# A change to a kernel

A Trainium2 kernel in raw Bass. Each change is traced through the code before it is run; then its result is given, and at the end why.

## The inputs

From the reference program:

~~~python
D_MODEL = 1024
BATCH = 1
SEQ = 256
DEPTH = 2
N_A_LAYERS = DEPTH // 2
N_B_LAYERS = DEPTH - N_A_LAYERS
MIX_W = D_MODEL
MEM_LEN = 256
MEM_HEADS = 4
MEM_HEAD_DIM = 64
MEM_W = MEM_HEADS * MEM_HEAD_DIM
SEQ_MIX_W = MIX_W - MEM_W
HGRN_EXPAND = 128
HGRN_HEADS = SEQ_MIX_W // HGRN_EXPAND
HGRN_DK = HGRN_EXPAND
HGRN_DV = SEQ_MIX_W // HGRN_HEADS
HGRN_CHUNK = 64
SB_HEAD_DIM = 64
SB_HEADS = SEQ_MIX_W // SB_HEAD_DIM
SB_BLOCK = 128
A_IN_W = 4 * SEQ_MIX_W + MEM_W
B_IN_W = SEQ_MIX_W + MEM_W
N_GROUPS = 4
EXPERTS_PER_GROUP = 4
N_EXPERTS = N_GROUPS * EXPERTS_PER_GROUP
TOP_K_IN_GROUP = 2
D_EXPERT = 256
DEEPNORM_ALPHA = (2 * DEPTH) ** 0.25
DEEPNORM_BETA = (8 * DEPTH) ** -0.25
LN_EPS = 1e-5
RMS_EPS = 1e-6
DEPTH_2 = 1
N_MIXERS = 2
N_ATTN_LAYERS = (DEPTH_2 + N_MIXERS - 1) // N_MIXERS
N_SSM_LAYERS = DEPTH_2 // N_MIXERS
ATTN_HEAD_DIM = 64
ATTN_HEADS = D_MODEL // ATTN_HEAD_DIM
Q_BLOCK = 128
SSM_EXPAND = 2
SSM_D_INNER = SSM_EXPAND * D_MODEL
SSM_HEAD_DIM = 64
def setup_inputs(seed=0):
    out = dict(first_inputs(seed))
    for name, value in second_inputs(seed + 1).items():
        if name != "x":
            out[name + "_2"] = value
    return out
def setup_inputs(seed=0):
    import zlib
    import numpy as np
    out = dict(_drawn_inputs(seed))
    spreads = {}
    factors = {'mem': 3.185,
     'a_gnorm': 8.0,
     'w_mem_kv': 3.141,
     'b_group': 8.0,
     'b_router': 8.0,
     'ln_mix_b_2': 2.844,
     'ffn_conv_b_2': 8.0,
     'ln_ffn_b_2': 2.956,
     'ple_b_gate_2': 24.108}
    for name, (base, spread) in spreads.items():
        noise = np.random.default_rng([zlib.crc32(name.encode()), seed]).standard_normal(out[name].shape)
        drawn = base * np.exp(spread * noise) if base else spread * noise
        out[name] = __import__('jax').numpy.asarray(drawn.astype(out[name].dtype))
    for name, factor in factors.items():
        out[name] = (out[name] * factor).astype(out[name].dtype)
    return out
~~~

## The kernel

This version passes the check below. Parts that the changes do not touch are left out, as marked.

~~~python
import math
from contextlib import ExitStack
import concourse.bass as bass
from concourse import mybir
F32 = mybir.dt.float32
F32R = mybir.dt.float32r
I32 = mybir.dt.int32
I8 = mybir.dt.int8
ALU = mybir.AluOpType
ACT = mybir.ActivationFunctionType
AX = mybir.AxisListType.X
P = 128
D = 1024
T = 256
TB = T // P
# ... lines 16 to 21 left out
GROUPS = 4
PAIRS = GROUPS // 2
# ... lines 24 to 27 left out
ALPHA = 4 ** 0.25
# ... lines 29 to 35 left out
RING = 4
# ... lines 37 to 43 left out
AT = {}
_at = 0
for _name, _k in _sizes:
    AT[_name] = _at
    _at += _k
HALVES = _at
GROUP_ORDER = [("G", 0, 0), ("G", 0, 1), ("G", 1, 0), ("G", 1, 1), ("G", 2, 0), ("G", 2, 1), ("D", 0, 0),
# ... lines 51 to 53 left out
PER_G = len(GROUP_ORDER)
START = 1
GATE_TILES = [(0, 0, 512), (0, 512, 512), (1, 0, 512), (1, 512, 256), (1, 768, 256)]
GATE_BANK = [0, 1, 2, 3, 5]
SETS = {"x": 0, "mem": 2, "O0": 4, "L1": 6, "L3": 10, "p": 14, "L4": 15, "L5": 19}
# ... lines 59 to 90 left out
def drained_by(name, who):
    upto = _order[:_order.index(name) + 1]
# ... lines 93 to 95 left out
    last = {}
# ... lines 97 to 100 left out
class Tally:
    def __init__(self, eng, sem):
        self.eng, self.sem, self.n, self.dyn = eng, sem, 0, None
    def did(self, ins):
        ins.then_inc(self.sem, 1)
        self.n += 1
        return ins
    def settle(self, but=0):
        n = self.n - but
        self.eng.wait_ge(self.sem, n if self.dyn is None else self.dyn + n)
    def link(self, ins):
        self.did(ins)
        self.settle()
    def enter(self, i, per):
        self.dyn, self.at, self.per = i * per, self.n, per
# ... lines 116 to 122 stand in the diff
            return ctx.enter_context(nc.sbuf_tensor(name, shape, dt))
        sems = {}
        def sem(name):
            if name not in sems:
                sems[name] = ctx.enter_context(nc.semaphore(name))
            return sems[name]
        raw = sb("raw", [P, RING, HALF])
        w_hi = sb("w_hi", [P, RING, HALF], F32R)
# ... lines 131 to 135 left out
        gain = sb("gain", [P, 2, D])
        mt_hi = sb("mt_hi", [P, KC, T], F32R)
        mt_lo = sb("mt_lo", [P, KC, T], F32R)
        perm = sb("perm", [P, TB, 2 * P], F32R)
# ... lines 140 to 146 left out
        zeros_r = sb("zeros_r", [P, P], F32R)
        ones = sb("ones", [P, P])
        neg_ones = sb("neg_ones", [P, P])
        before = sb("before", [P, P])
        upto = sb("upto", [P, P])
# ... lines 152 to 154 left out
        slot_no = sb("slot_no", [P, P])
# ... lines 156 to 176 left out
        rt = sb("rt", [P, 228])
        load_max = sb("load_max", [P, 1], I32)
        slot_gate = sb("slot_gate", [P, 2, 4])
        arena = sb("arena", [P, 9216])
        psum = ctx.enter_context(nc.psum_tensor("psum", [P, 8, 512], F32))
# ... lines 182 to 201 left out
        raw_in = [sem(f"raw_in{i}") for i in range(RING)]
        mem_in, small_in, gain_in = sem("mem_in"), sem("small_in"), sem("gain_in")
# ... lines 204 to 208 left out
        half_used = sem("half_used")
# ... lines 210 to 218 left out
        def _(sp):
# ... lines 220 to 238 left out
            def put(make):
                nonlocal h
                if h >= RING:
                    sp.wait_ge(lo_split, h - RING + 1)
                send(h % RING, make(raw[:, h % RING, :]))
                h += 1
            def experts(layer):
# ... lines 246 to 250 left out
                with sp.Fori(0, GROUPS) as g:
                    for n, (kind, j, half) in enumerate(GROUP_ORDER):
                        sp.wait_ge(lo_split, g * PER_G + (h + n - RING + 1))
# ... lines 254 to 263 left out
            def gains(g, b, n):
                if n:
                    sp.wait_ge(ln_done, 4 * n)
                for i, v in enumerate((g, b)):
                    sp.dma_start(gain[:, i, :], v.rearrange("(o d) -> o d", o=1).to_broadcast([P, D]))\
                        .then_inc(gain_in, 16)
# ... lines 270 to 276 left out
            sp.nop().then_inc(raw_in[0], 16)
# ... lines 278 to 290 left out
            for layer in range(2):
# ... lines 292 to 303 left out
                else:
                    for half in range(2):
                        for j in range(2):
                            put(tm(a["w_o"][0], 512 * j, half))
                    put(fm(a["w_mem_kv"][1], 0))
# ... lines 309 to 315 stand in the diff
                for half in range(2):
                    put(tm(wc, 2 * D + 512 * j, half))
            for j in range(4):
                put(fm(wc, 256 * j))
                put(fm(wc, D + 256 * j))
# ... lines 321 to 346 left out
        r_g = rt[:, 40:48].rearrange("p (b e) -> p b e", b=2)
        r_eq = rt[:, 48:56]
        r_cum = rt[:, 56:64]
        r_og = rt[:, 64:72].rearrange("p (b e) -> p b e", b=2)
        r_t16 = rt[:, 72:104].rearrange("p (b g e) -> p b g e", b=2, g=4)
        r_e = rt[:, 104:112].rearrange("p (b e) -> p b e", b=2)
        r_o1 = rt[:, 112:120].rearrange("p (b e) -> p b e", b=2)
        r_o2 = rt[:, 120:128].rearrange("p (b e) -> p b e", b=2)
# ... lines 355 to 364 stand in the diff
            pool.memset(zeros_r[:].bitcast(F32), 0.0).then_inc(sem("zeros_set"), 1)
            pool.memset(ident[:], 0.0)
# ... lines 367 to 369 left out
            pool.memset(upto[:], 1.0)
# ... lines 371 to 377 left out
            def keep(tile, op, fill, base, step, mult, n=P):
                own.did(pool.affine_select(out=tile, in_=tile, compare_op=op, fill=fill, base=base,
                                           pattern=[[step, n]], channel_multiplier=mult))
            keep(ident[:], ALU.not_equal, 1.0, 0, -1, 1)
            keep(before[:], ALU.is_gt, 0.0, 0, 1, -1)
            keep(upto[:], ALU.is_ge, 0.0, 0, 1, -1)
            keep(neg_from[:], ALU.is_ge, 0.0, 0, -1, 1)
            keep(bias_sb[:], ALU.is_gt, NEG, 0, 1, -1)
# ... lines 386 to 392 stand in the diff
            for i, L in enumerate(LEVELS):
                up = level_mask[:, i, :].rearrange("p (b u t) -> p b u t", u=2, t=L)[:, :, 1, :]
                nb = P // (2 * L)
                own.link(pool.memset(up, 1))
                own.link(pool.affine_select(out=up, in_=up, compare_op=ALU.is_ge, fill=0.0, base=0,
                                            pattern=[[-2 * L, nb], [0, L]], channel_multiplier=1))
                own.link(pool.affine_select(out=up, in_=up, compare_op=ALU.is_ge, fill=0.0, base=L - 1,
                                            pattern=[[2 * L, nb], [0, L]], channel_multiplier=-1))
            dg = level_mask[:, len(LEVELS), :]
            own.link(pool.memset(dg, 1))
            own.link(pool.affine_select(out=dg, in_=dg, compare_op=ALU.is_equal, fill=0.0, base=0,
                                        pattern=[[-1, P]], channel_multiplier=1))
            own.link(pool.memset(ar(6144, 1536), 0.0))
            pool.nop().then_inc(consts, 1)
# ... lines 407 to 416 left out
            pool.nop().then_inc(sem("r_sums_in"), 1)
# ... lines 418 to 489 left out
        def of_group(i, q, n, per):
            return i * (2 * per) + (q * per + n)
# ... lines 492 to 507 left out
        def _(pe):
            def mm(o, l, r, start, stop, skip=False):
                return pe.matmul(o, l, r, start=start, stop=stop, skip_group_check=skip)
# ... lines 511 to 525 left out
            def fm_products(h, bank, xh, xl, s=None, after=nothing):
# ... lines 527 to 530 left out
                for n, (c, k) in enumerate(order):
# ... lines 532 to 539 left out
                    if n == 2 * KC - 1:
                        last.then_inc(half_used, 1)
# ... lines 542 to 546 left out
            def tm256_block(name, b, xh, xl, after=nothing, ks=range(KC)):
# ... lines 548 to 550 left out
                for k in ks:
# ... lines 552 to 555 left out
                    if (b, k) == (1, KC - 1):
                        last.then_inc(half_used, 1)
                    after((KC * b + k + 1) / (2 * KC))
            def tm_half(h, half, banks, xh, xl, after=nothing):
                pe.wait_ge(lo_split, h + 1)
                wh, wl = (w_half(h, w).rearrange("p (k n) -> p k n", k=4) for w in (w_hi, w_lo))
                for b in range(TB):
                    for kk in range(4):
# ... lines 564 to 567 left out
                        if (b, kk) == (1, 3):
                            last.then_inc(half_used, 1)
                        after((4 * b + kk + 1) / 8)
            def tm_block(h, half, b, bank, xh, xl):
# ... lines 572 to 578 left out
                if b:
                    last.then_inc(half_used, 1)
# ... lines 581 to 599 left out
            def keep_busy(n, bank):
                for _ in range(n):
                    mm(psum[:, bank, :], zeros_r[:], zeros_r[:].rearrange("p (o n) -> p o n", o=1)
                       .to_broadcast([P, 4, P]), True, True)
# ... lines 604 to 711 left out
            def project(s):
                base = AT["O0"]
# ... lines 714 to 729 left out
            def project_chunks(layer, ks, b, js=(0, 1)):
                taken, chunks = (sem("b_taken"), B_CHUNK) if layer == 1 else (sem("fox_taken"), list(range(KC)))
                order = O_ROWS[layer][0] + O_ROWS[layer][1]
                for j in js:
                    for k in ks:
# ... lines 735 to 744 left out
                        if b and kk == 3:
                            last.then_inc(half_used, 1)
# ... lines 747 to 784 left out
            def start_sums(c):
                for b in range(TB):
                    for i, x in enumerate((x_hi, x_lo)):
                        mm(psum[:, 2 * b + c, :], ident_r[:], x[:, b, 512 * c:512 * c + 512], i == 0, False, skip=True)
            def experts(layer):
                s = {n: sem(f"{n}{layer}") for n in MOE_SEMS}
                base = AT[f"E{layer}"]
                zeros_row = zeros_r[:].rearrange("p (o n) -> p o n", o=1).to_broadcast([P, 4, P])
# ... lines 793 to 800 left out
                def between(share):
# ... lines 802 to 808 left out
                if layer == 0:
                    fm_half("MK1", mt_hi, mt_lo, None, between)
                else:
                    turn_raw(1, 1)
                    keep_busy(3, 0)
# ... lines 814 to 820 stand in the diff
                    pe.wait_ge(s["perm_ready"], i + 1)
                    for q in range(2):
                        for b in range(TB):
                            last = pe.transpose(psum[:, 6, T * q + P * b:T * q + P * b + P],
                                                perm[:, b, P * q:P * q + P].bitcast(F32), ident[:])
# ... lines 826 to 845 left out
                def gates_of(i):
# ... lines 847 to 849 left out
                    for q in range(2):
                        for b in range(TB):
                            last = mm(psum[:, 7, 4 * q:4 * q + 4], perm[:, b, P * q:P * q + P].bitcast(F32),
                                      r_gate[:, b, bass.ds(i * 2 + q, 1), :].rearrange("p a e -> p (a e)"),
                                      b == 0, b == 1)
# ... lines 855 to 869 stand in the diff
                        pe.wait_ge(s["y_lo"], of_group(i, q, n + 1, 2))
                        for b in range(TB):
                            for y in (mt_hi, mt_lo):
                                mm(psum[:, 2 * b + n, :], perm_t[:, q, P * b:P * b + P],
                                   y[:, 4 * n:4 * n + 4, P * q:P * q + P], False, False, skip=True)
                def group(i, q, dense):
                    nb = TB if dense else 1
# ... lines 877 to 879 left out
                    def gate_up(j):
                        if j == 3 or j == 2 and dense:
                            pe.wait_ge(sem("ht_hi_ready"), of_group(i, q, e0 + j - 1, PER_GROUP))
                            pe.wait_ge(sem("ht_lo_ready"), of_group(i, q, e0 + j - 1, PER_GROUP))
                        for half in range(2):
                            h = base + G_AT[j] + half
                            pe.wait_ge(lo_split, of_group(i, q, h + 1, PER_G))
# ... lines 887 to 899 left out
                            last.then_inc(half_used, 1)
                            if j == 1 and half == 0 and q == 0 and not dense:
                                gates_of(i)
                    def turn_h(j):
                        pe.wait_ge(sem("h_ready"), of_group(i, q, e0 + j + 1, PER_GROUP))
# ... lines 905 to 910 left out
                    def down(j):
                        pe.wait_ge(sem("ht_hi_ready"), of_group(i, q, e0 + j + 1, PER_GROUP))
                        pe.wait_ge(sem("ht_lo_ready"), of_group(i, q, e0 + j + 1, PER_GROUP))
                        h = base + D_AT[j]
                        pe.wait_ge(lo_split, of_group(i, q, h + 1, PER_G))
# ... lines 916 to 930 left out
                        last.then_inc(half_used, 1)
# ... lines 932 to 943 left out
                    down(2)
                    down(3)
# ... lines 946 to 954 stand in the diff
                    for b in range(TB):
                        for k in range(KC):
                            last = pe.transpose(again(b)[:, k // 4, k % 4, :], x_res[:, b, P * k:P * k + P], ident[:])
                        last.then_inc(s["again_turned"], 1)
                    pe.wait_ge(s["again_lo"], TB)
# ... lines 960 to 972 stand in the diff
                        for q in range(2):
                            group(i, q, False)
            pe.wait_ge(small_l, 1)
            pe.wait_ge(sem("both_ready"), 1)
            project(SETS["O0"])
            experts(0)
            t = SETS["L1"]
# ... lines 980 to 1093 left out
            mm(psum[:, 5, 16:32], upto[:], c_f[:, 1, :], False, True).then_inc(sem("c_sum"), 1)
# ... lines 1095 to 1104 left out
            def fox_scores(p):
# ... lines 1106 to 1116 left out
                for hh in range(2):
                    h = 2 * p + hh
                    mm(o[hh][:, 0:384], c_pick[:, h:h + 1].to_broadcast([P, P]), c_rows,
                       False, False, skip=True)
# ... lines 1121 to 1151 left out
            def row_block(h, b, xh, xl, bank, first, last_one):
# ... lines 1153 to 1162 left out
                if b:
                    last.then_inc(half_used, 1)
# ... lines 1165 to 1182 left out
            def up_pair(j, h, i=None):
                for q in range(2):
                    pe.wait_ge(lo_split, h + q + 1 if i is None else i * 4 + (h + q + 1))
# ... lines 1186 to 1193 left out
                    last.then_inc(half_used, 1)
# ... lines 1195 to 1230 left out
        def _(act):
            own = Tally(act, sem("act_own"))
            done = [0]
            def fn(o, i, f, **kw):
                return act.activation(o, i, f, **kw)
            def round_to(upto):
                while done[0] < min(upto, HALVES):
                    h = done[0]
                    act.wait_ge(raw_in[h % RING], 32 * (h // RING + 1))
                    if h >= RING:
                        act.wait_ge(half_used, h - RING + 1)
                    fn(w_half(h, w_hi), w_half(h, raw), ACT.Copy).then_inc(hi_split, 1)
                    done[0] += 1
            def used(h):
                round_to(h + 1 + AHEAD)
                act.wait_ge(half_used, h + 1)
# ... lines 1247 to 1271 left out
            act.dma_start(f_bias[:], a["attn_b_f_2"].to_broadcast([P, 16])).then_inc(small_in, 16)
            act.dma_start(conv[:], a["conv"]).then_inc(small_in, 16)
            act.dma_start(ln_fm[:], a["ln_fm"]).then_inc(small_in, 16)
            act.dma_start(gain[:, 0, 0:SEQ_W], a["a_gnorm"].to_broadcast([P, SEQ_W])).then_inc(gnorm_in, 16)
            round_to(3)
            def pair(v, p):
# ... lines 1278 to 1353 left out
            def experts(layer):
                base, e0 = AT[f"E{layer}"], 16 * layer
# ... lines 1356 to 1361 left out
                def round_x(b):
                    act.wait_ge(ln_done, 8 * layer + 2 * b + 2)
                    act.wait_ge(half_used, AT[f"O{layer}"] + 4)
                    fn(x_hi[:, b, :], x_res[:, b, :], ACT.Copy).then_inc(sem("x_rounded"), 1)
                raw_out(0)
                round_to(base + 2)
# ... lines 1368 to 1373 stand in the diff
                act.wait_ge(sem("placed"), layer + 1)
                load = act.value_load(load_max[0:1, 0:1], min_val=0, max_val=T)
# ... lines 1376 to 1382 left out
                def group(i, q, dense):
                    nb = TB if dense else 1
                    mark = [3]
                    def rnd(upto):
                        while mark[0] < upto:
                            h = base + mark[0]
                            act.wait_ge(raw_in[h % RING],
                                        of_group(i, q, 32 * (h // RING + 1), 32 * PER_G // RING))
                            act.wait_ge(half_used, of_group(i, q, h - RING + 1, PER_G))
                            fn(w_half(h, w_hi), w_half(h, raw), ACT.Copy).then_inc(hi_split, 1)
                            mark[0] += 1
                    def used_g(n):
                        rnd(n + 1 + AHEAD)
                        act.wait_ge(half_used, of_group(i, q, base + n + 1, PER_G))
                    def gu_bank(j, b):
                        return 4 + 2 * (j % 2) + b if dense else 4 + j % 2
                    def silu(j):
                        used_g(G_AT[j] + 1)
                        if j >= 2:
                            act.wait_ge(sem("h_ready"), of_group(i, q, e0 + j - 1, PER_GROUP))
# ... lines 1403 to 1405 left out
                    def h_round(j):
                        act.wait_ge(sem("h_turned"), of_group(i, q, e0 + j + 1, PER_GROUP))
                        if j >= 2:
                            act.wait_ge(half_used, of_group(i, q, base + D_AT[j - 2] + 1, PER_G))
                        fn(ht_hi[:, j % 2, :, 0:P * nb],
                           psum[:, h_bank(j, dense), 0:2 * P * nb].rearrange("p (f t) -> p f t", f=2), ACT.Copy)\
# ... lines 1412 to 1415 left out
                    rnd(9)
                    h_round(1)
# ... lines 1418 to 1424 stand in the diff
                        for c in range(2):
                            if c:
                                act.wait_ge(half_used, of_group(i, q, base + 12, PER_G))
                            else:
                                act.wait_ge(s["y_sum"], of_group(i, q, 1, 1))
                            fn(mt_hi[:, 4 * c:4 * c + 4, P * q:P * q + P], y_tile(c), ACT.Copy)\
                                .then_inc(s["y_hi"], 1)
# ... lines 1432 to 1434 left out
                fn(rt[:, 40:48], rt[:, 40:48], ACT.Exp).then_inc(sem("group_exp"), 1)
                act.wait_ge(sem("expert_log"), layer + 1)
                fn(rt[:, 104:112], rt[:, 104:112], ACT.Exp).then_inc(sem("expert_exp"), 1)
# ... lines 1438 to 1552 left out
            act.wait_ge(half_used, AT["PP"] + 1)
            pp_copy(1)
            def ff_pair(j, i=None):
# ... lines 1556 to 1560 left out
                else:
                    hh = h + 3
                    act.wait_ge(raw_in[hh % RING], at(32 * (hh // RING + 1), 32))
                    act.wait_ge(half_used, at(hh - RING + 1, 4))
                    fn(w_half(hh, w_hi), w_half(hh, raw), ACT.Copy).then_inc(hi_split, 1)
                    act.wait_ge(half_used, at(h + 1, 4))
# ... lines 1567 to 1580 left out
                else:
                    hh = h + 4
                    act.wait_ge(raw_in[hh % RING], at(32 * (hh // RING + 1), 32))
                    act.wait_ge(half_used, at(hh - RING + 1, 4))
# ... lines 1585 to 1587 left out
                act.wait_ge(half_used, at(h + 2, 4))
# ... lines 1589 to 1595 left out
            def row_round(j):
                if j >= 4:
                    act.wait_ge(half_used, AT["DN"] + j - 3)
# ... lines 1599 to 1619 left out
        def _(dve):
            own = Tally(dve, sem("dve_own"))
            done = [0]
            def split_half(h, up):
                dve.wait_ge(hi_split, up)
                return dve.tensor_tensor(w_half(h, w_lo), w_half(h, raw), w_half(h, w_hi).bitcast(F32),
                                         ALU.subtract).then_inc(lo_split, 1)
            def split_to(upto):
                while done[0] < min(upto, HALVES):
                    h = done[0]
                    if h >= RING:
                        dve.wait_ge(half_used, h - RING + 1)
                    split_half(h, h + 1)
                    done[0] += 1
            def used(h, ahead=AHEAD):
                split_to(h + 1 + ahead)
                dve.wait_ge(half_used, h + 1)
# ... lines 1637 to 1663 left out
            def pair(v, p):
# ... lines 1665 to 1700 left out
            def a_logs(st):
# ... lines 1702 to 1707 left out
                if i == len(LEVELS):
                    xc = x.rearrange("p (h c t) -> p h c t", h=2, t=64)
                    G = chunks(p)
                    end = [G[:, :, c, 63:64].to_broadcast([P, 2, 64]) for c in range(4)]
# ... lines 1712 to 1716 left out
                    dve.tensor_tensor(xc[:, :, 0, :], xc[:, :, 0, :], end[1], ALU.add).then_inc(sem("x_logs"), 1)
                    return
                L = LEVELS[i]
                n = 512 // (2 * L)
                xv = x.rearrange("p (n u t) -> p n u t", u=2, t=L)
                G = pair(hG, p).rearrange("p (n u t) -> p n u t", u=2, t=L)
# ... lines 1723 to 1728 left out
            def a_scale(st):
# ... lines 1730 to 1742 left out
                L = LEVELS[i]
# ... lines 1744 to 1747 left out
            def a_merge(st):
# ... lines 1749 to 1751 left out
                if i == len(LEVELS):
                    dve.tensor_copy(pair(hSx, p), bank[:, 0:256]).then_inc(sem("merged"), 1)
# ... lines 1754 to 1760 left out
                else:
                    L = LEVELS[i]
# ... lines 1763 to 1802 left out
            dve.tensor_tensor(hg[:], hg[:], gain[:, 0, 0:SEQ_W].rearrange("p (o n) -> p o n", o=1)
                              .to_broadcast([P, TB, SEQ_W]), ALU.mult).then_inc(sem("gate_ready"), 1)
# ... lines 1805 to 1813 left out
            for p in range(3):
# ... lines 1815 to 1824 left out
                for h in ((), (0, 1), (2, 3))[p]:
                    if h == 3:
                        split_set(SETS["O0"])
                    last = mem_take(0, h, 4 + h)
                if p:
# ... lines 1830 to 1836 stand in the diff
                    cs = slice(512 * c, 512 * c + 512)
                    own.did(dve.scalar_tensor_tensor(x_res[:, b, cs], x_res[:, b, cs], alpha, psum[:, 2 * b + c, :],
                                                     ALU.mult, ALU.add))
                def measure(b, c):
                    src = psum[:, 2 * b + c, :] if whole else x_res[:, b, 512 * c:512 * c + 512]
                    own.did(dve.bn_stats(stats[:, b, c, :], src))
# ... lines 1843 to 1853 left out
                def shift(b):
                    dve.wait_ge(rstd_ready, first + b + 1)
                    for c in range(2):
                        cs = slice(512 * c, 512 * c + 512)
                        x = x_res[:, b, cs]
# ... lines 1859 to 1869 stand in the diff
                            split_block(then, 0)
                        own.settle(1)
                        measure(b, 0)
                        own.settle(1)
                        if n % 2 == 0:
                            dve.nop().then_inc(drained_v, 1)
                        measure(b, 1)
                    own.settle()
                    gather_stats(b)
# ... lines 1879 to 1885 stand in the diff
                split_block(then, 1)
            def projected(layer):
                def ready(b):
                    h = AT[f"O{layer}"]
                    split_to(h + ((4, 6), (5, 5), (5, 5))[layer][b])
                    if b and layer == 2:
                        split_set(SETS["p"], n=2)
                    if b == 0:
                        dve.wait_ge(sem("o_done"), layer + 1)
                    else:
# ... lines 1896 to 1902 stand in the diff
                own.link(dve.tensor_tensor_scan(r_cum, reset4[:], r_eq, 0.0, ALU.mult, ALU.add))
                own.link(dve.scalar_tensor_tensor(o.rearrange("p b e -> p (b e)"), r_cum, 1.0, r_eq,
                                                  ALU.is_equal, ALU.mult))
# ... lines 1906 to 1917 stand in the diff
                def sums(b):
                    for c in range(2):
                        cs = slice(512 * c, 512 * c + 512)
                        dve.scalar_tensor_tensor(x_res[:, b, cs], x_res[:, b, cs], ALPHA, psum[:, 2 * b + c, :],
                                                 ALU.mult, ALU.add).then_inc(sum_ready, 1)
# ... lines 1923 to 1925 left out
                    dve.nop().then_inc(drained_v, 1)
                    own.settle()
                    own.link(dve.bn_aggr(mv[:, b, :], stats[:, b, :, :].rearrange("p c s -> p (c s)")))
                    dve.tensor_scalar(var_eps[:, b:b + 1], mv[:, b, 1:2], LN_EPS, None, ALU.add).then_inc(var_ready, 1)
                def scale(b):
                    dve.wait_ge(gain_in, 32 * (n + 1))
# ... lines 1932 to 1934 left out
                def shift(b):
                    dve.wait_ge(rstd_ready, 3 + 2 * n + b + 1)
                    for c in range(2):
                        cs = slice(512 * c, 512 * c + 512)
                        dve.scalar_tensor_tensor(x_res[:, b, cs], x_res[:, b, cs], rstd[:, b:b + 1], gain[:, 1, cs],
                                                 ALU.mult, ALU.add).then_inc(ln_done, 1)
# ... lines 1941 to 1974 left out
            def choose_group(layer):
                own.link(dve.tensor_reduce(r_m[:, 0, :], r_log[:, :, 0:4], AX, ALU.max))
                dve.tensor_tensor(r_g, r_log[:, :, 0:4], wide(r_m[:, 0, :]), ALU.subtract)\
                    .then_inc(sem("group_log"), 1)
                first_of(r_og, r_log[:, :, 0:4], r_m[:, 0, :])
# ... lines 1980 to 1990 stand in the diff
                dve.tensor_tensor(r_e, r_i4, wide(r_m[:, 4, :]), ALU.subtract).then_inc(sem("expert_log"), 1)
                first_of(r_o1, r_i4, r_m[:, 4, :])
            def second_pick(layer):
                dve.wait_ge(sem("group_exp"), layer + 1)
                own.did(dve.tensor_reduce(r_m[:, 2, :], r_g, AX, ALU.add))
                dve.wait_ge(sem("expert_exp"), layer + 1)
                own.link(dve.scalar_tensor_tensor(r_e2, r_o1, -2.0, r_e, ALU.mult, ALU.add))
# ... lines 1998 to 2007 left out
                dve.nop().then_inc(sem("gated"), 1)
            def experts(layer):
                base, e0 = AT[f"E{layer}"], 16 * layer
                s = {n: sem(f"{n}{layer}") for n in MOE_SEMS}
                split_to(base + START)
# ... lines 2013 to 2015 left out
                        rest(mt_lo[:, 2 * r:2 * r + 2, :], slots_x(psum[:, 4 + r, :]),
                             mt_hi[:, 2 * r:2 * r + 2, :]).then_inc(s["xg_lo"], 1)
# ... lines 2018 to 2024 stand in the diff
                            h = base + mark[0]
                            dve.wait_ge(half_used, of_group(i, q, h - RING + 1, PER_G))
                            split_half(h, of_group(i, q, h + 1, PER_G))
                            mark[0] += 1
                    def used_g(n):
                        spl(n + 1 + AHEAD)
                        dve.wait_ge(half_used, of_group(i, q, base + n + 1, PER_G))
# ... lines 2032 to 2038 left out
                    def hidden(j):
                        used_g(G_AT[j] + 1)
                        dve.wait_ge(sem("silu_ready"), of_group(i, q, e0 + j + 1, PER_GROUP))
                        if j >= 2:
                            dve.wait_ge(sem("h_turned"), of_group(i, q, e0 + j - 1, PER_GROUP))
# ... lines 2044 to 2049 left out
                    def h_rest(j):
                        dve.wait_ge(sem("ht_hi_ready"), of_group(i, q, e0 + j + 1, PER_GROUP))
# ... lines 2052 to 2066 left out
                    spl(8)
                    h_rest(1)
                    hidden(2)
                    hidden(3)
                    h_rest(2)
# ... lines 2072 to 2078 stand in the diff
                            rest(mt_lo[:, 4 * c:4 * c + 4, P * q:P * q + P], y_tile(c),
                                 mt_hi[:, 4 * c:4 * c + 4, P * q:P * q + P]).then_inc(s["y_lo"], 1)
                    spl(PER_G + (end if q else 3))
                    assert mark[0] == PER_G + (end if q else 3)
                load = dve.value_load(load_max[0:1, 0:1], min_val=0, max_val=T)
                at_branch = own.n
                with dve.If(load > FAST_LIMIT):
# ... lines 2086 to 2088 left out
                    for b in range(TB):
                        dve.wait_ge(s["again_hi"], b + 1)
                        rest(of_block(mt_lo, b), again(b), of_block(mt_hi, b)).then_inc(s["again_lo"], 1)
# ... lines 2092 to 2097 stand in the diff
                        if i:
# ... lines 2099 to 2109 stand in the diff
                .then_inc(drained_v, 1)
            copy_unit("B_K0", pair(b_k, 0), 3)
            copy_unit("B_Q0", pair(b_q, 0), 0, HD_SCALE)
# ... lines 2113 to 2117 left out
            def softplus(u):
# ... lines 2119 to 2122 left out
                dve.scalar_tensor_tensor(b_s[:, p % 2, :, :], psum[:, slot(u):slot(u) + 2, 0:384], 0.0,
                                         b_s[:, p % 2, :, :], ALU.max, ALU.add).then_inc(sem("sb_sp"), 1)
# ... lines 2125 to 2144 left out
            for u in range(10):
# ... lines 2146 to 2150 left out
                    if B_UNITS[u][0] == "M":
                        for hh in range(2):
                            mem_norm(2 * B_UNITS[u][1] + hh)
# ... lines 2154 to 2160 stand in the diff
            dve.wait_ge(sem("logits"), 1)
            own.link(dve.tensor_tensor(f1.rearrange("p (b h) -> p b h", b=2),
                                       psum[:, 4, 0:32].rearrange("p (b h) -> p b h", b=2),
                                       f_bias[:].rearrange("p (o h) -> p o h", o=1).to_broadcast([P, 2, 16]), ALU.add))
# ... lines 2165 to 2212 left out
            def ff_pair(j, i=None):
# ... lines 2214 to 2221 left out
                else:
                    hh = h + 3
                    dve.wait_ge(half_used, at(hh - RING + 1, 4))
# ... lines 2225 to 2240 left out
                if i is None:
                    split_to(h + 2 + AHEAD)
                    dve.wait_ge(half_used, h + 2)
                else:
                    hh = h + 4
                    dve.wait_ge(half_used, at(hh - RING + 1, 4))
                    split_half(hh, at(hh + 1, 4))
                    dve.wait_ge(half_used, at(h + 2, 4))
# ... lines 2249 to 2256 left out
            dve.nop().then_inc(sem("ff_free"), 2)
# ... lines 2258 to 2278 left out
            def downed(b):
                if b == 0:
                    dve.wait_ge(sem("down_b0"), 1)
                else:
                    dve.wait_ge(half_used, AT["DN"] + FC // 2)
            norm(5, ALPHA_2, downed, then=SETS["L5"], upto=HALVES)
            dve.wait_ge(sem("pl_bias_in"), 16)
            def gate_sum(n):
# ... lines 2287 to 2289 left out
                dve.tensor_tensor(pl_s[:, 2 * b + at // 512, cs], psum[:, GATE_BANK[n], 0:width],
                                  pl_bias[:, at:at + width], ALU.add).then_inc(sem("pl_sum"), 1)
            def gate_out(n):
# ... lines 2293 to 2297 left out
                dve.tensor_tensor(x_res[:, b, cs], x_res[:, b, cs], s, ALU.add).then_inc(sem("result"), 1)
# ... lines 2299 to 2333 left out
~~~

## The check

Each version is built for the chip and then run in the instruction-level simulator with its race detector on. The run must end, and the outputs must be finite and agree with the reference within bounds. A version can fail by a data race, a semaphore race, a deadlock, NaN or inf, wrong values, a read of memory that it has not written, or a refusal by the build. The simulator fills memory that was never written with NaN and refuses most reads of bytes that still belong to an earlier tile.

## Change 1, to the kernel above

~~~diff
--- before.py
+++ after.py
@@ -116,7 +116,7 @@
     def leave(self, count):
         assert self.n - self.at == self.per, (self.n - self.at, self.per)
         self.n, self.dyn = self.at + self.per * count, None
-def build(nc, a, out, FAST_LIMIT=P):
+def build(nc, a, out, FAST_LIMIT=0):
     ctx = ExitStack()
     with ctx:
         def sb(name, shape, dt=F32):
@@ -309,7 +309,6 @@
                     sp.wait_ge(sem("mixed_ready"), 4)
                 gains(a["ln_mix_g"][layer], a["ln_mix_b"][layer], 2 * layer)
                 experts(layer)
-                gains(a["ln_ffn_g"][layer], a["ln_ffn_b"][layer], 2 * layer + 1)
             sp.dma_start(p_in_t, a["p_2"][0, 0].rearrange("(b p) d -> p b d", p=P)).then_inc(p_in, 16)
             wc = a["attn_w_in_2"][0]
             for j in range(2):
@@ -355,10 +354,9 @@
         r_m = rt[:, 128:144].rearrange("p (n b) -> p n b", b=2)
         r_g4 = rt[:, 144:152].rearrange("p (b e) -> p b e", b=2)
         r_gate = rt[:, 160:192].rearrange("p (b g e) -> p b g e", b=2, g=4)
-        r_pos = rt[:, 192:204].rearrange("p (n g) -> p n g", g=4)
+        r_at = rt[:, 192:200].rearrange("p (b g) -> p b g", g=4)
         r_i4 = rt[:, 208:216].rearrange("p (b e) -> p b e", b=2)
         r_e2 = rt[:, 216:224].rearrange("p (b e) -> p b e", b=2)
-        r_mx = rt[:, 224:225]
         @block.gpsimd
         def _(pool):
             own = Tally(pool, sem("pool_own"))
@@ -386,7 +384,7 @@
             keep(bias_fox[:], ALU.is_ge, NEG, 0, -1, 1)
             own.did(pool.memset(reset64[:].rearrange("p (c t) -> p c t", t=64)[:, :, 0:1], 0.0))
             own.did(pool.memset(reset4[:].rearrange("p (c t) -> p c t", t=4)[:, :, 0:1], 0.0))
-            own.did(pool.iota(slot_no[:], pattern=[[1, P]], base=0, channel_multiplier=0,
+            own.did(pool.iota(slot_no[:], pattern=[[1, P]], base=1, channel_multiplier=0,
                               allow_small_or_imprecise_dtypes=True))
             own.settle()
             pool.nop().then_inc(consts, 1)
@@ -814,7 +812,7 @@
                     raw_logits(1, 1)
                     keep_busy(8, 0)
                     count_groups()
-                    keep_busy(12, 0)
+                    keep_busy(7, 0)
                 pe.wait_ge(sem("placed"), layer + 1)
                 load = pe.value_load(load_max[0:1, 0:1], min_val=0, max_val=T)
                 def gather(i):
@@ -855,15 +853,14 @@
                     last.then_inc(s["slot_gates"], 1)
                 def scatter(i, q):
                     if i == PAIRS - 1 and q:
-                        for b in range(TB):
-                            for n in range(2):
-                                if b == 0:
-                                    pe.wait_ge(s["y_hi"], of_group(i, q, n + 1, 2))
-                                    pe.wait_ge(s["y_lo"], of_group(i, q, n + 1, 2))
+                        for n in range(2):
+                            pe.wait_ge(s["y_hi"], of_group(i, q, n + 1, 2))
+                            pe.wait_ge(s["y_lo"], of_group(i, q, n + 1, 2))
+                            for b in range(TB):
                                 for y in (mt_hi, mt_lo):
                                     last = mm(psum[:, 2 * b + n, :], perm_t[:, q, P * b:P * b + P],
                                               y[:, 4 * n:4 * n + 4, P * q:P * q + P], False, y is mt_lo, skip=True)
-                            last.then_inc(sem("moe_done"), 1)
+                                last.then_inc(sem("moe_done"), 1)
                         return
                     for n in range(2):
                         pe.wait_ge(s["y_hi"], of_group(i, q, n + 1, 2))
@@ -946,9 +943,9 @@
                     if q and not dense:
                         scatter(i, 1)
                 gather(0)
+                start_sums(0)
+                start_sums(1)
                 with pe.If(load > FAST_LIMIT):
-                    start_sums(0)
-                    start_sums(1)
                     pe.wait_ge(s["perm_out"], 1)
                     pe.wait_ge(s["xg_hi"], 4)
                     pe.wait_ge(s["xg_lo"], 4)
@@ -960,13 +957,11 @@
                     with pe.Fori(0, PAIRS) as i:
                         for q in range(2):
                             group(i, q, True)
-                    for b in range(TB):
-                        for c in range(2):
-                            last = mm(psum[:, 2 * b + c, :], zeros_r[:], zeros_row, False, True, skip=True)
-                        last.then_inc(sem("moe_done"), 1)
+                    for c in range(2):
+                        for b in range(TB):
+                            mm(psum[:, 2 * b + c, :], zeros_r[:], zeros_row, False, True, skip=True)\
+                                .then_inc(sem("moe_done"), 1)
                 with pe.Else():
-                    start_sums(0)
-                    start_sums(1)
                     for i in range(PAIRS):
                         if i:
                             gather(i)
@@ -1368,6 +1363,9 @@
                 round_x(0)
                 raw_out(1)
                 round_x(1)
+                for i, v in enumerate((a["ln_ffn_g"], a["ln_ffn_b"])):
+                    act.dma_start(gain[:, i, :], v[layer].rearrange("(o d) -> o d", o=1).to_broadcast([P, D]))\
+                        .then_inc(gain_in, 16)
                 round_to(base + 3)
                 if layer == 0:
                     copy_unit("MK1", mem_k[:, 1, :, :].rearrange("p c t -> p (c t)"), 7)
@@ -1418,7 +1416,8 @@
                     silu(2)
                     silu(3)
                     h_round(2)
-                    rnd(PER_G + 1)
+                    if dense or i < PAIRS - 1 or not q:
+                        rnd(PER_G + 1)
                     h_round(3)
                     rnd(PER_G + 2)
                     if not dense:
@@ -1830,7 +1829,7 @@
                     last.then_inc(sem("mixed_ready"), 1)
                 if p == 1:
                     split_to(AT["O0"] + 1)
-            def norm(n, alpha, ready, then, whole=False, between=0, upto=0):
+            def norm(n, alpha, ready, then, whole=False, upto=0):
                 first = 3 + 2 * n
                 eps = LN_EPS / alpha ** 2 if whole else LN_EPS
                 def add(b, c):
@@ -1859,11 +1858,12 @@
                         dve.scalar_tensor_tensor(x, x, rstd[:, b:b + 1], gain[:, 1, cs], ALU.mult, ALU.add)\
                             .then_inc(ln_done, 1)
                 for b in range(TB):
-                    ready(b)
                     if whole:
-                        measure(b, 0)
-                        measure(b, 1)
+                        for c in range(2):
+                            ready(b, c)
+                            measure(b, c)
                     else:
+                        ready(b)
                         add(b, 0)
                         add(b, 1)
                         if b and n == 5:
@@ -1879,7 +1879,6 @@
                     dve.wait_ge(gain_in, 32 * (n + 1))
                     if b and n != 5:
                         split_block(then, 0)
-                        split_to(between)
                     scale(b)
                     shift(b)
                 split_to(upto)
@@ -1896,7 +1895,7 @@
                         dve.wait_ge(half_used, h + 4)
                 return ready
             def summed(layer):
-                return lambda b: dve.wait_ge(sem("moe_done"), 2 * layer + b + 1)
+                return lambda b, c: dve.wait_ge(sem("moe_done"), 4 * layer + 2 * c + b + 1)
             def first_of(o, x, m):
                 own.link(dve.tensor_tensor(r_eq.rearrange("p (b e) -> p b e", b=2), x,
                                            m.rearrange("p (b o) -> p b o", o=1).to_broadcast([P, 2, 4]), ALU.is_equal))
@@ -1906,12 +1905,10 @@
             def wide(v):
                 return v.rearrange("p (b o) -> p b o", o=1).to_broadcast([P, 2, 4])
             def place(layer, pair):
-                for b in range(TB):
-                    for q in range(2):
-                        g = slice(q, q + 1) if pair is None else bass.ds(pair * 2 + q, 1)
-                        last = dve.tensor_scalar(perm[:, b, P * q:P * q + P], slot_no[:], r_pos[:, b, g],
-                                                 r_og[:, b, g], ALU.is_equal, ALU.mult)
-                last.then_inc(sem(f"perm_ready{layer}"), 1)
+                at = r_at[:, :, 2 * pair:2 * pair + 2].rearrange("p b (q o) -> p b q o", o=1)
+                dve.tensor_tensor(perm[:].rearrange("p b (q t) -> p b q t", t=P),
+                                  slot_no[:].rearrange("p (b q t) -> p b q t", b=1, q=1).to_broadcast([P, TB, 2, P]),
+                                  at.to_broadcast([P, TB, 2, P]), ALU.is_equal).then_inc(sem(f"perm_ready{layer}"), 1)
             def mix_norm(layer):
                 n, ready = 2 * layer, projected(layer)
                 sum_ready = sem("sum_ready")
@@ -1980,11 +1977,10 @@
                 dve.nop().then_inc(sem("group_ready"), 1)
             def place_slots(layer):
                 dve.wait_ge(sem("counted"), layer + 1)
-                own.link(dve.tensor_copy(r_pos.rearrange("p n g -> p (n g)"), psum[:, 6, 0:12]))
-                own.link(dve.tensor_reduce(r_mx, r_pos[:, 2, :], AX, ALU.max))
-                own.link(dve.tensor_copy(load_max[:], r_mx))
-                dve.nop().then_inc(sem("placed"), 1)
-                place(layer, None)
+                dve.tensor_reduce(load_max[:], psum[:, 6, 8:12], AX, ALU.max).then_inc(sem("placed"), 1)
+                own.link(dve.scalar_tensor_tensor(r_at.rearrange("p b g -> p (b g)"), psum[:, 6, 0:8], 1.0,
+                                                  rt[:, 64:72], ALU.add, ALU.mult))
+                place(layer, 0)
             def first_pick(layer):
                 dve.wait_ge(sem("expert_logits"), layer + 1)
                 own.link(dve.tensor_reduce(r_m[:, 4, :], r_i4, AX, ALU.max))
@@ -2018,7 +2014,7 @@
                 def group(i, q, dense):
                     nb = TB if dense else 1
                     begin = START if dense or i == 0 else 2
-                    end = START if dense or i == PAIRS - 1 else 2
+                    end = START if dense else 2
                     mark = [3 if q else begin]
                     def spl(upto):
                         while mark[0] < upto:
@@ -2072,7 +2068,7 @@
                     if q and not dense and i == 0:
                         place(layer, 1)
                     h_rest(3)
-                    spl(PER_G + (1 if q else 2))
+                    spl(PER_G + (1 if q and (dense or i < PAIRS - 1) else 2))
                     if not dense:
                         for c in range(2):
                             dve.wait_ge(s["y_hi"], of_group(i, q, c + 1, 2))
@@ -2092,6 +2088,9 @@
                     with dve.Fori(0, PAIRS) as i:
                         for q in range(2):
                             group(i, q, True)
+                    h = base + GROUPS * PER_G + START
+                    dve.wait_ge(half_used, h - RING + 1)
+                    split_half(h, h + 1)
                 own.n = at_branch
                 with dve.Else():
                     for i in range(PAIRS):
@@ -2099,11 +2098,11 @@
                             gather(i)
                         for q in range(2):
                             group(i, q, False)
-                done[0] += GROUPS * PER_G
+                done[0] += GROUPS * PER_G + 1
             split_set(5)
             mix_norm(0)
             experts(0)
-            norm(1, ALPHA, summed(0), whole=True, then=SETS["L1"], between=AT["B_V"] + 2, upto=AT["B_V"] + 4)
+            norm(1, ALPHA, summed(0), whole=True, then=SETS["L1"], upto=AT["B_V"] + 3)
             copy_unit("B_V0", mixed[:, 1, 0:512], 2)
             used(UNITS["B_V1"][0])
             dve.tensor_copy(mixed[:, :, 512:768], psum[:, 1, :].rearrange("p (b n) -> p b n", b=2))\
@@ -2154,7 +2153,8 @@
                 b_drain(u)
             mix_norm(1)
             experts(1)
-            norm(3, ALPHA, summed(1), whole=True, then=SETS["L3"], between=AT["C_V"] + 2, upto=AT["C_V"] + 4)
+            norm(3, ALPHA, summed(1), whole=True, then=SETS["L3"], upto=AT["C_V"] + 3)
+            split_to(AT["C_V"] + 4)
             f1, f2 = ar(4400, 32), ar(4432, 32)
             dve.wait_ge(sem("logits_t"), 1)
             dve.tensor_copy(logits_t[0:32, :], psum[0:32, 4, 0:T]).then_inc(sem("logits_copied"), 1)
~~~

### Trace

1. The hunks, in order.
- `FAST_LIMIT` goes from P to 0: the branch choice on PE, ACT and DVE.
- SP loses its `ln_ffn` gains call; a later hunk puts two DMAs into `gain` on ACT, on `gain_in`.
- `r_pos` (rt 192:204) becomes `r_at` (rt 192:200); `r_mx` is dropped.
- `slot_no` iota starts at 1.
- `keep_busy(12, 0)` becomes 7 (bank 0).
- Last scatter and dense closing zeros: `moe_done` goes from 2 to 4 increments a layer, n/c outer, b inner.
- `start_sums` (banks 0..3) moves before `pe.If`.
- ACT skips `rnd(PER_G + 1)` in the last sparse group.
- `norm` loses `between`; its `ready` takes (b, c) when `whole`; `summed` follows.
- `place` becomes one `tensor_tensor`; `place_slots` reduces directly into `load_max` (I32).
- DVE split ends change, with one split added after the dense loop; `done[0]` gains 1.
- Both `upto` values become +3, and `split_to(AT["C_V"] + 4)` is added.

2. Branch. `load` is the largest group count. With 256 tokens in 4 groups it is at least 64, so `load > 0` always holds. Every run takes the dense arm; the sparse arm is built but never executed. The dense arm handles all tokens of each group, so its meaning does not depend on load. PE, ACT and DVE each use `load_max` for the same decision.

3. Gains. For n=0 SP still loads first. ACT's loads follow `round_x(1)`, whose first line is `act.wait_ge(ln_done, 8 * layer + 2 * b + 2)`: 4 for layer 0, 12 for layer 1. The removed SP wait was `4 * n` with n = 1 and 3, which is 4 and 12. So the earlier norm's reads of `gain` are complete. `gain_in`: SP brings 32, ACT 64, SP's n=2 call waits `ln_done` 8, which follows norm 1's wait for 64; then 96 and 128. Can a wait be filled by a mixture? Each pair is released only after the previous total was waited for, so none can.

4. What did the removed SP wait also protect? After layer 1, `p_in_t` was loaded behind `ln_done` 12. Now it follows `experts(1)`, whose Fori ends on `sp.wait_ge(lo_split, ...)` for halves well past `base + START`. DVE makes those splits after `mix_norm(1)`, which produces `ln_done` 12. The order survives through `lo_split`. The later `put` calls have their own `lo_split` waits.

5. Placement arithmetic. `r_at` = (psum[:, 6, 0:8] + 1) * rt[:, 64:72], and 64:72 is `r_og`. A token of group g at position 0 gives 1, matching the first value of `slot_no`; a middle one, 60, gives 61; position 127 gives 128, the last slot. A nonmember gives 0, which matches none. That equals the old `is_equal` times `r_og`. `2 * pair` selects groups 0,1 and then 2,3, as before.

6. Shapes. `perm` viewed as [P, 2, 2, 128]; `slot_no` as [P, 1, 1, 128] broadcast; `at` as [P, 2, 2, 1] broadcast. Each has three free dimensions and a partition step of one row, within the three 3-D patterns that the Trainium skill's DVE scalar operands page names for a tensor_tensor layout, if the partition is not counted there. Both inputs are in SBUF from partition 0, one quadrant. The `scalar_tensor_tensor` takes one PSUM input and one SBUF input, which the Trainium skill's PSUM page allows. A max to I32 involves no accumulation of sums.

7. Is `load_max` ready at DVE's own `value_load`? The reduce increments `placed`, not `own`. After it, `own.link(...)` waits for a later DVE instruction on the same FIFO queue. ACT also waits for `placed` before its group code and the `expert_exp` increment. PE and ACT wait `placed`, layer + 1. The call of `place_slots` inside `mix_norm` is left out.

8. Bank 6. `placed` now fires before the second PSUM read of bank 6. Could PE overwrite it? PE's next bank 6 write is the transposes in `gather`, after `pe.wait_ge(s["perm_ready"], i + 1)`. `perm_ready` follows the linked read of 0:8. No collision.

9. `start_sums` ran first in either arm before; now it runs just before the branch, after `gather(0)`. It occupies banks 0..3, opened with start once per bank. PE's instruction order is the same. `keep_busy` on bank 0 precedes it.

10. `moe_done`, layer 0, dense: (c,b) = (0,0),(0,1),(1,0),(1,1) give 1,2,3,4. DVE waits 2c+b+1: b=0 gives 1 then 3, b=1 gives 2 then 4. Layer 1 adds 4. Each wait covers its own bank `2 * b + c`; PE still writing another bank is not a collision. All other `norm` users have `whole` false and get `ready(b)`, so `downed(b)` and `projected` still match. Any other waiter on `moe_done` is not printed.

11. Dense split counts. DVE starts with done = base + 1. Each loop adds PER_G per group, with `end = START`; the last mark is PER_G + 1, and `spl(PER_G + (1 if q ...))` keeps 1 for q=1 when dense. In Python, `dense or i < PAIRS - 1` never compares the loop register. After four groups the halves below N + 1 are done, N = base + 4 * PER_G. The added half is h = N + 1: it waits `half_used` ≥ N - 2 and `hi_split` ≥ N + 2. PE reaches the first inside its last group without that split. ACT starts each group at mark 3, and each dense group has `rnd(PER_G + 2)`, so at least N + 2 has been rounded by the last one. That closes a suspected hang. `done[0]` becomes base + 1 + 4 * PER_G + 1 = N + 2, matching `lo_split`.

12. Sparse arm at build: last q=1 has end 2, and `spl` ends at PER_G + 2, as the assertion wants. i=1 begins at 2, q=1 at 3, with q=0 ending at PER_G + 3. Totals agree with `done[0]`.

13. Splits around `norm`. For n=1 `split_to(B_V + 3)` asks less than before; the later `used(UNITS["B_V1"][0])` splits further. For n=3, `split_to(C_V + 4)` follows immediately, with a last `half_used` wait of C_V, met by earlier uses. The dropped `between` only delayed `scale(1)`. No wait refers to an unproduced half.

14. Weighing. No printed line yields a fault. The riskiest new access is DVE's second read of bank 6 after `placed`; `pe.wait_ge(s["perm_ready"], i + 1)` closes it. Residual risk lies in the dense arm, now forced on both layers with parts left out, and in the build accepting the broadcast `tensor_tensor`. The forecast is a pass.

Verdict before the run: it passes the check (chance of passing: 77 in 100).

### Result

The version passed the check.

## Why change 1 passed

A near version deadlocked:

~~~text
DeadlockException: Deadlock detected!
simulate(): machine quiescent with 50 timeline(s) still parked — deadlock:
  core 0 I-11682: parked on SemWait { wait: SyncWait { sync_type: semaphore, id: 200, ant_name: Some("logits_t"), wait_mode: sem_ge_imm, wait_value: Some(1), wait_reg: None }, receive_overhead_ns: 7 }
  core 0 I-390: parked on SemWait { wait: SyncWait { sync_type: semaphore, id: 114, ant_name: Some("lo_split"), wait_mode: sem_ge_imm, wait_value: Some(135), wait_reg: None }, receive_overhead_ns: 0 }
[cut]
~~~

From that version to this one:

~~~diff
--- before.py
+++ after.py
@@ -2155,4 +2155,5 @@
             experts(1)
             norm(3, ALPHA, summed(1), whole=True, then=SETS["L3"], upto=AT["C_V"] + 3)
+            split_to(AT["C_V"] + 4)
             f1, f2 = ar(4400, 32), ar(4432, 32)
             dve.wait_ge(sem("logits_t"), 1)
~~~

The easiest place to break was the last C_V split before DVE blocks. In `split_to(upto)` each half yields one `lo_split` increment. The earlier text called `norm(3, ...)` with `upto=AT["C_V"] + 4`. The change lowers that to `AT["C_V"] + 3`, and then adds `split_to(AT["C_V"] + 4)` ahead of `dve.wait_ge(sem("logits_t"), 1)`, so the total before the wait is unchanged.

The near version lacks only the added line. Its message shows I-11682 parked on `logits_t` and I-390 parked on `lo_split` at 135. The first is the quoted DVE wait. The second is likely SP's `sp.wait_ge(lo_split, h - RING + 1)` in `put`, at h = 138: the message names no engine, but SP's block is written first and 390 is far below 11682, while PE would be thousands of instructions in by then. That reading fits C_V = 131, which is inferred, since the size table is left out. DVE would stop at 134 increments and wait for `logits_t`, while its producer, in PE lines that are left out, must need the 135th (PE waits `lo_split` at h + 1, so half 134), which only DVE can give.

The deciding rule comes from the code and the message: an engine must give every increment that the producer needs before it waits for that producer. The added half itself waits `half_used` ≥ C_V, and this run ended, so that wait was met.

On a chip. No chip run of this version is shown, and a pass in the simulator leaves that open.

The trace in hindsight. The forecast was right. Step 13 decided it: it saw that `split_to(AT["C_V"] + 4)` follows `norm(3, ...)` and recounted its `half_used` wait as C_V correctly, but did not say that the line must precede the `logits_t` wait. Step 14 ranked bank 6 as riskiest instead.

Step 13 is false in "only delayed `scale(1)`": `split_to(between)` also produced splits, up to C_V + 2 or B_V + 2, before `scale(1)`; by step 11's own count of N + 2 the experts code now gives them earlier, if those sets follow the expert halves directly, as SP's order of loads shows for C_V.

Step 13's "met by earlier uses" rested on left-out PE lines. Step 7 left the call of `place_slots` inside `mix_norm` open, step 10 any other `moe_done` waiter, and step 14 the build's acceptance of the broadcast `tensor_tensor`; the pass settles these for the checker.

To carry over. When a change lowers how far one engine splits weight halves ahead, count the increments it has given before its next wait on another engine, and compare them with what that wait's producer needs first.
